# A change to a kernel

A Trainium2 kernel in raw Bass. Each change is traced through the code before it is run; then its result is given, and at the end why.

## The inputs

From the reference program:

~~~python
D_MODEL = 1024
BATCH = 1
SEQ = 2048
DEPTH = 1
DEC_BATCH = 8
DEC_SEQ = 16
PAST_LEN = 256
CHUNK = 64
LEFT_CHUNKS = 8
LEFT_CONTEXT = LEFT_CHUNKS * CHUNK
MIX_WIDTH = D_MODEL
HEAD_DIM = 64
ATT_WIDTH = MIX_WIDTH // 2
RWKV_WIDTH = MIX_WIDTH - ATT_WIDTH
ATT_HEADS = ATT_WIDTH // HEAD_DIM
RWKV_HEADS = RWKV_WIDTH // HEAD_DIM
MAX_REL_DIST = 128
DECAY_LORA = 64
ICLR_LORA = 64
RMS_EPS = 1e-6
GN_EPS = 64e-5
ATT_COLS = 4 * ATT_WIDTH
RWKV_SHIFT_COLS = 3 * RWKV_WIDTH + DECAY_LORA + ICLR_LORA
IN_COLS = ATT_COLS + RWKV_SHIFT_COLS + RWKV_WIDTH
kernel_name = 'hymba_chunkattn_rwkv7_stream_step'
F32 = jnp.float32
_drawn_inputs = setup_inputs
def setup_inputs(seed: int = 0) -> dict:
    key = jax.random.key(seed)
    ks = jax.random.split(key, 24)
    n = lambda i, shape: jax.random.normal(ks[i], shape, F32)
    win = min(LEFT_CONTEXT, PAST_LEN)
    return {
        'x_prompt': n(0, (BATCH, SEQ, D_MODEL)),
        'x_sample': n(1, (DEC_BATCH, DEC_SEQ, D_MODEL)),
        'cache_attn_k': n(2, (DEPTH, DEC_BATCH, ATT_HEADS, win, HEAD_DIM)),
        'cache_attn_v': n(3, (DEPTH, DEC_BATCH, ATT_HEADS, win, HEAD_DIM)),
        'state_rwkv_wkv': 0.1 * n(4, (DEPTH, DEC_BATCH, RWKV_HEADS, HEAD_DIM, HEAD_DIM)),
        'state_rwkv_shift': n(5, (DEPTH, DEC_BATCH, 1, RWKV_SHIFT_COLS)),
        'norm_gain': 1.0 + 0.05 * n(6, (DEPTH, D_MODEL)),
        'w_in': n(7, (DEPTH, D_MODEL, IN_COLS)) * D_MODEL ** -0.5,
        'q_norm_gain': 1.0 + 0.05 * n(8, (DEPTH, HEAD_DIM)),
        'k_norm_gain': 1.0 + 0.05 * n(9, (DEPTH, HEAD_DIM)),
        'rel_pos_bias': 0.1 * n(10, (DEPTH, ATT_HEADS, 2 * MAX_REL_DIST + 1)),
        'shift_mix': jax.random.uniform(ks[11], (DEPTH, RWKV_SHIFT_COLS), F32),
        'decay_base': jax.random.uniform(ks[12], (DEPTH, RWKV_WIDTH), F32, -6.0, -1.0),
        'decay_lora_up': 0.1 * n(13, (DEPTH, DECAY_LORA, RWKV_WIDTH)),
        'iclr_base': 0.1 * n(14, (DEPTH, RWKV_WIDTH)),
        'iclr_lora_up': n(15, (DEPTH, ICLR_LORA, RWKV_WIDTH)) * ICLR_LORA ** -0.5,
        'key_remove_scale': 0.85 + 0.05 * n(16, (DEPTH, RWKV_WIDTH)),
        'key_iclr_scale': 1.0 + 0.05 * n(17, (DEPTH, RWKV_WIDTH)),
        'bonus_scale': 0.1 * n(18, (DEPTH, RWKV_HEADS, HEAD_DIM)),
        'out_norm_gain': 1.0 + 0.05 * n(19, (DEPTH, RWKV_WIDTH)),
        'out_norm_bias': 0.01 * n(20, (DEPTH, RWKV_WIDTH)),
        'w_out': n(21, (DEPTH, MIX_WIDTH, D_MODEL)) * MIX_WIDTH ** -0.5,
    }
def setup_inputs(seed=0):
    import zlib
    import numpy as np
    out = dict(_drawn_inputs(seed))
    spreads = {}
    factors = {'q_norm_gain': 8.0, 'rel_pos_bias': 8.0, 'out_norm_gain': 3.085, 'out_norm_bias': 23.124}
    for name, (base, spread) in spreads.items():
        noise = np.random.default_rng([zlib.crc32(name.encode()), seed]).standard_normal(out[name].shape)
        drawn = base * np.exp(spread * noise) if base else spread * noise
        out[name] = __import__('jax').numpy.asarray(drawn.astype(out[name].dtype))
    for name, factor in factors.items():
        out[name] = (out[name] * factor).astype(out[name].dtype)
    return out
~~~

## The kernel

This version passes the check below. Parts that the changes do not touch are left out, as marked.

~~~python
import math
from contextlib import ExitStack
import concourse.bass as bass
from concourse import mybir
F32 = mybir.dt.float32
F32R = mybir.dt.float32r
ACT = mybir.ActivationFunctionType
ALU = mybir.AluOpType
AX_X = mybir.AxisListType.X
P = 128
D = 1024
KT = D // P
HD = 64
H = 8
PAIRS = H // 2
AW = H * HD
# ... lines 17 to 20 left out
SLOTS = 5
WIN = SLOTS * P
# ... lines 23 to 25 left out
CH = 64
# ... lines 27 to 39 left out
def clear_semaphores(nc, held):
    with nc.Block() as block:
        @block.gpsimd
        def _(pool):
            numbers = sorted(sem.num for sem in held)
            first = numbers[0]
            for now, after in zip(numbers, numbers[1:] + [None]):
                if after != now + 1:
                    pool.sem_clear(range(first, now + 1))
                    first = after
# ... lines 50 to 56 left out
XS_BLOCKS, V_BLOCKS = (0, 1, 2, 3, 4, 5, 6, 7, 12), (8, 9, 10, 11)
XS_TILES = len(XS_BLOCKS)
def shift_units():
    units = []
    for g, n in enumerate(SIZES):
        blocks, values = [(g, c, None) for c in range(XS_TILES)], [(g, None, a) for a in range(n)]
        at = 5 if g == 0 else 0
# ... lines 64 to 69 left out
def shift_stores(j, before):
    return sum(q % 2 == j for q, (g, c, a) in enumerate(SHIFT_UNITS[:before]) if c is not None)
class Shared:
    def __init__(self, nc, ctx):
# ... lines 74 to 95 left out
        self.shift_w_first = [self.place("shift_w_" + n, [P, SHIFT_W0, KT, P], AT_W + i * SHIFT_W0 * D, F32R) for i, n in enumerate(("hi", "lo"))]
        self.shift_x_first = [self.place("shift_x_" + n, [P, KT, GT, P], AT_X + (2 * i + 1) * GT * D, F32R) for i, n in enumerate(("hi", "lo"))]
        self.xs = [self.place(f"xs{i}", [P, XS_TILES, P], w) for i, w in enumerate((AT_XS0, AT_XS1))]
        self.consts, self.params = self.place("consts", [P, CONST_W], AT_CONSTS), self.place("params", [P, PARAMS_W], AT_PARAMS)
        self.gate_w = [self.place("gate_w_" + n, [P, 2, KT, AW], AT_X + i * KT * D, F32R) for i, n in enumerate(("hi", "lo"))]
        self.gate_x = [self.place("gate_x_" + n, [P, KT, P], AT_GATE_X + i * D, F32R) for i, n in enumerate(("hi", "lo"))]
        self.out_w = [self.place("out_w_" + n, [P, KT, D], AT_X + i * KT * D, F32R) for i, n in enumerate(("hi", "lo"))]
        self.z_gate, self.z_att, self.z = ([self.place(f"{n}{i}", [P, 2, AW], AT_TEMP + (2 * m + i) * D) for i in range(2)]
                                           for m, n in enumerate(("z_gate", "z_att", "z")))
# ... lines 105 to 107 left out
RING = SLOTS + 1
GAIN_AT, QK_GAIN_AT, FAR_AT, K_GAIN_AT, ATT_CONST_W = 0, KT, KT + 2, KT + 2 + H, KT + 2 + H + HD
def attention_phase(nc, io, shared):
    with ExitStack() as ctx:
# ... lines 112 to 117 left out
        def bank(name, n=1):
            return ctx.enter_context(nc.psum_tensor("a_ps_" + name, [P, n * 512], F32))
        QKV = 3 * AW
        NP = 4
        OLD = WIN - P
        PAIR_W = 2 * WIN
        def at(name, shape, word, dt=F32):
            return shared.place("a_" + name, shape, word, dt)
        w_hi, w_lo = (at(n, [P, KT, QKV], AT_X + i * KT * QKV, F32R) for i, n in enumerate(("w_hi", "w_lo")))
        x_tok = at("x", [P, D], AT_XT)
        xT = [at(f"xT{i}", [P, KT, P], word) for i, word in enumerate((AT_RAW, AT_RAW + D, AT_XT + D))]
        x_hi, x_lo = ([sb(f"x_{n}0", [P, KT, P], F32R), at(f"x_{n}1", [P, KT, P], AT_XT + (2 + i) * D, F32R)]
                      for i, n in enumerate(("hi", "lo")))
        stage = at("stage", [P, 3 * QKV], AT_TEMP)
        probs = [stage[:, i * PAIR_W:(i + 1) * PAIR_W].rearrange("p (e w) -> p e w", e=2) for i in range(2)]
        pT = stage[:, 2 * PAIR_W:3 * PAIR_W].rearrange("p (e j n) -> p e j n", e=2, j=SLOTS)
# ... lines 134 to 140 left out
        rstd, row = sb("rstd", [P, DEC + 1]), sb("row", [P, P])
# ... lines 142 to 153 left out
        ps_proj, ps_s, ps_p, ps_turn, ps_out = bank("proj"), bank("s", 3), bank("p", 2), bank("turn"), bank("out")
# ... lines 155 to 180 left out
        def first_slot(t):
            return max(SLOTS - 1 - t, 0)
        def ring(t, j):
            return (t - (SLOTS - 1) + j) % RING
        @block.sync
        def _(sp):
# ... lines 187 to 205 left out
            def store_kv(t):
                rows = slice((t - 12) * P, (t - 11) * P)
# ... lines 208 to 273 left out
        def _(pool):
            nc.gpsimd.memset(ident[:], 0.0).then_inc(ident_zero, 1)
            pool.wait_ge(ident_zero, 1)
            nc.gpsimd.affine_select(out=ident[:], in_=ident[:], compare_op=ALU.not_equal, fill=1.0, base=0,
# ... lines 278 to 306 left out
            nc.gpsimd.memset(new_bias[0:CH, :, P - CH:P], MASKED).then_inc(bias_ready, 1)
# ... lines 308 to 312 left out
            nc.gpsimd.memset(old_bias[CH:P, :, 0:CH], MASKED).then_inc(bias_ready, 1)
# ... lines 314 to 325 left out
        def _(act):
# ... lines 327 to 378 left out
            def exps(t, c):
                s, lo = NP * t + c, first_slot(t)
# ... lines 381 to 383 left out
                for e in range(2):
                    nc.scalar.activation(probs[s % 2][:, e, lo * P:WIN], probs[s % 2][:, e, lo * P:WIN], ACT.Exp,
                                         bias=neg_max[s % 2][:, e:e + 1],
                                         accum_out=row_sum[t % 2][:, 2 * c + e:2 * c + e + 1]).then_inc(p_ready, 1)
            def read_pT(t, c):
                s, lo = NP * t + c, first_slot(t)
                act.wait_ge(p_turned, s + 1)
                wait(act, pv_done, s)
                if lo < SLOTS - 1:
                    nc.scalar.activation(pT[:, :, lo:SLOTS - 1, :].rearrange("p e j n -> p e (j n)"),
                                         ps_p[:].rearrange("p (e n) -> p e n", e=2)[:, :, lo * P:OLD], ACT.Copy)
                nc.scalar.activation(pT[:, :, SLOTS - 1, :], ps_newest, ACT.Copy).then_inc(pT_ready, 1)
            def read_oT(t):
                act.wait_ge(pv_done, NP * (t + 1))
                wait(act, o_turned, t)
                nc.scalar.activation(oT[:], ps_out[:].rearrange("p (c n) -> p c n", c=NP), ACT.Copy).then_inc(oT_ready, 1)
# ... lines 400 to 463 left out
        def _(dve):
# ... lines 465 to 481 left out
            def bias_and_max(t, c):
                s, lo = NP * t + c, first_slot(t)
# ... lines 484 to 488 left out
                if lo * P < OLD:
                    nc.vector.scalar_tensor_tensor(out=out[:, :, lo * P:OLD], in0=ps_old[:, :, lo * P:OLD], scalar=SCALE,
                                                   in1=old_bias[:, 2 * c:2 * c + 2, lo * P:OLD], op0=ALU.mult,
# ... lines 492 to 494 left out
                nc.vector.tensor_reduce(neg_max[s % 2], out[:, :, lo * P:WIN], AX_X, ALU.max, negate=True).then_inc(max_ready, 1)
# ... lines 496 to 536 left out
                scale_qk(t + 1, 1)
                bias_and_max(t, 3)
            split_shift_w()
            normalise(TILES - 2)
            invert(TILES - 1)
            for k in range(4):
                split_shift_x(k)
            normalise(TILES - 1)
        @block.tensor
        def _(pe):
            def first_projection():
                pe.wait_ge(x_hi_ready, 1)
                pe.wait_ge(x_lo_ready, 1)
                for k in range(KT):
                    pe.wait_ge(w_lo_ready, k + 1)
                    for g in range(3):
                        for i, (a, w) in enumerate(((x_hi, w_hi), (x_hi, w_lo), (x_lo, w_hi))):
                            mm = nc.tensor.matmul(ps_s[:, g * 512:(g + 1) * 512], a[0][:, k, :], w[:, k, g * AW:(g + 1) * AW],
                                                  start=(k == 0 and i == 0), stop=(k == KT - 1 and i == 2))
                        if k == KT - 1:
                            mm.then_inc(proj_ready, 1)
            def projection(n):
                for g in range(3):
                    for k in range(KT):
                        for i, (a, w) in enumerate(((x_hi, w_hi), (x_hi, w_lo), (x_lo, w_hi))):
                            if k == 0 and i == 0:
                                if g == 0:
                                    pe.wait_ge(x_hi_ready, n + 1)
                                    pe.wait_ge(x_lo_ready, n + 1)
                                if n > 1 or g > 0:
                                    pe.wait_ge(proj_read, 3 * n + g)
                            mm = nc.tensor.matmul(ps_proj[:], a[n % 2][:, k, :], w[:, k, g * AW:(g + 1) * AW],
                                                  start=(k == 0 and i == 0), stop=(k == KT - 1 and i == 2))
                            if k == KT - 1 and i == 2:
                                mm.then_inc(proj_ready, 1)
                            yield
            def turn_qk(n, g):
                pe.wait_ge(qk_scaled, 2 * n + g + 1)
                wait(pe, qkT_ready, 2 * n + g)
                if g == 0:
                    wait(pe, out_ready, n - 2)
                for c in range(NP):
                    last = nc.tensor.transpose(ps_turn[:, c * P:(c + 1) * P], qk[:, g, c * P:(c + 1) * P], ident[:])
                last.then_inc(qk_turned, 1)
            def scores(t, c):
                s, lo = NP * t + c, first_slot(t)
                if c == 0:
                    pe.wait_ge(qkT_ready, 2 * t + 2)
                    if t == 0:
                        pe.wait_ge(proj_read, 3)
                wait(pe, new_biased, s)
                wait(pe, old_biased, s - NP)
                wait(pe, pT_ready, s - 1)
                def product(e, a, b, out):
                    half, r = slice(e * HD, (e + 1) * HD), ring(t, a)
                    return nc.tensor.matmul(out, qT[t % 2][half, c, :], kT[half, c, r:r + b - a, :].rearrange("p j n -> p (j n)"),
                                            start=True, stop=True)
                product(0, SLOTS - 1, SLOTS, ps_new[:, 0, :]).then_inc(new_scored, 1)
                cut = next((j for j in range(lo + 1, SLOTS - 1) if ring(t, j) == 0), SLOTS - 1)
                for a, b in ((lo, cut), (cut, SLOTS - 1)):
                    for e in (1, 0):
                        if a < b:
                            product(e, a, b, ps_old[:, e, a * P:b * P])
                pe.wait_ge(new_scored, s + 1)
                product(1, SLOTS - 1, SLOTS, ps_new[:, 1, :]).then_inc(scored, 1)
            def turn_probs(t, c):
                s, lo = NP * t + c, first_slot(t)
                pe.wait_ge(p_ready, 2 * s + 2)
                wait(pe, pT_ready, s)
                for e in range(2):
                    for j in range(lo, SLOTS):
                        if j < SLOTS - 1:
                            nc.tensor.transpose(ps_p[:, e * 512 + j * P:e * 512 + (j + 1) * P], probs[s % 2][:, e, j * P:(j + 1) * P], ident[:])
                pe.wait_ge(new_biased, min(s + 2, NP * TILES))
                for e in range(2):
                    last = nc.tensor.transpose(ps_newest[:, e, :], probs[s % 2][:, e, OLD:WIN], ident[:])
                last.then_inc(p_turned, 1)
            def weigh_values(t, c):
                lo = first_slot(t)
                pe.wait_ge(pT_ready, NP * t + c + 1)
                if c == 0:
                    pe.wait_ge(proj_read, 3 * (t + 1))
                    wait(pe, oT_ready, t)
                for j in range(lo, SLOTS):
                    for e in range(2):
                        h = 2 * c + e
                        mm = nc.tensor.matmul(ps_out[e * HD:(e + 1) * HD, c * P:(c + 1) * P],
                                              v[:, ring(t, j), h * HD:(h + 1) * HD], pT[:, e, j, :],
                                              start=(j == lo), stop=(j == SLOTS - 1))
                mm.then_inc(pv_done, 1)
            def turn_o(t):
                pe.wait_ge(oT_ready, t + 1)
                pe.wait_ge(qkT_ready, min(2 * (t + 2), 2 * DEC) + 2)
                wait(pe, out_ready, t if t == TILES - 1 else 0)
                for c in range(NP):
                    last = nc.tensor.transpose(ps_turn[:, c * P:(c + 1) * P], oT[:, c, :], ident[:])
                last.then_inc(o_turned, 1)
            pe.wait_ge(ident_ready, 1)
            first_projection()
            ahead = projection(1)
            def fill(n):
                for _ in range(n):
                    next(ahead, None)
            fill(3 * KT)
            turn_qk(0, 0)
            turn_qk(0, 1)
            for t in range(TILES):
                if t > 0:
                    ahead = projection(t + 1)
                scores(t, 0)
                if t > 0:
                    weigh_values(t - 1, 2)
                if t > 1:
                    turn_o(t - 2)
                if t > 0:
                    turn_probs(t - 1, 3)
                fill(24 if t > 0 else 12)
                scores(t, 1)
                if t > 0:
                    weigh_values(t - 1, 3)
                turn_probs(t, 0)
                fill(24 if t > 0 else 12)
                scores(t, 2)
                weigh_values(t, 0)
                turn_qk(t + 1, 0)
                turn_probs(t, 1)
                fill(12)
                scores(t, 3)
                weigh_values(t, 1)
                turn_qk(t + 1, 1)
                turn_probs(t, 2)
                fill(12)
            weigh_values(TILES - 1, 2)
            turn_o(TILES - 2)
            turn_probs(TILES - 1, 3)
            weigh_values(TILES - 1, 3)
            turn_o(TILES - 1)
WIDTHS = (4, 8, 16, 32, 64)
def shape_constants():
    import numpy as np
    p = np.arange(P)[:, None]
    c = np.arange(P)[None, :]
    s = p % HD
    t = np.arange(HD)[None, :]
    out = {"ident": p == c, "head_ones": p // HD == c // HD, "head_of": p // HD == np.arange(2)[None, :],
           "stream_of": s // SL == np.arange(NS // 2)[None, :],
           "stream_cols": np.broadcast_to((np.arange(NS // 2)[:, None] == t // SL).reshape(1, -1), (P, NS // 2 * HD)),
           "eye": s == t, "pairs": (s // 2 == t // 2) & (s <= t)}
    for mode, size in (("p", CH), ("s", SL)):
        same = s // size == t // size
        out[f"gram_{mode}"] = np.concatenate([same & (s < t), same & (s <= t)], 1)
        out[f"run_{mode}"] = np.broadcast_to(np.arange(PAIRS * P)[None, :] % size != 0, (P, PAIRS * P))
    out["levels"] = np.concatenate([(s // w == t // w) & (s % w >= w // 2) & (t % w < w // 2) | (s == t)
                                    for w in WIDTHS], 1)
    return {k: np.ascontiguousarray(v, np.float32) for k, v in out.items()}
PARAMS = [(name, PAIRS) for name in ("decay_base", "iclr_base", "key_remove_scale", "key_iclr_scale", "bonus_scale")]
PARAMS += [("lora", AW), ("out_norm", 2 * AW // 2)]
PARAM_AT, PARAMS_W = {}, 0
for _name, _n in PARAMS:
    PARAM_AT[_name] = (PARAMS_W, _n)
    PARAMS_W += _n
CONST_AT, CONST_W = {}, 0
for _name, _v in shape_constants().items():
    CONST_AT[_name] = (CONST_W, _v.shape[1])
    CONST_W += _v.shape[1]
SHIFT_TILES = SHIFT_COLS // P
def rwkv_projection_phase(nc, io, shared):
    with ExitStack() as ctx:
        def sb(name, shape, dt=F32):
            return ctx.enter_context(nc.sbuf_tensor("j_" + name, shape, dt))
        held = []
        def sem(name):
            held.append(ctx.enter_context(nc.semaphore("j_" + name)))
            return held[-1]
        def at(name, shape, word, dt=F32):
            return shared.place("j_" + name, shape, word, dt)
        W_PARTS = ((0, SHIFT_W0, AT_W), (4, 7, AT_TEMP), (7, SHIFT_TILES, None))
        def weights(n, i):
            parts, tensors = [], []
            for a, b, word in W_PARTS:
                size, name = (b - a) * D, f"w_{n}{a}_"
                t = shared.shift_w_first[i] if a == 0 else sb(name, [P, b - a, KT, P], F32R) if word is None else at(name, [P, b - a, KT, P], word + i * size, F32R)
                parts += [t[:, c] for c in range(b - a)]
                tensors.append(t)
            first = V_BLOCKS[0] - W_PARTS[2][0]
            return parts, tensors[2][:, first:first + len(V_BLOCKS)]
        w_hi, v_w_hi = weights("hi", 0)
        out = [sb(f"out{i}", [P, GT * P]) for i in range(2)]
        w_lo, v_w_lo = weights("lo", 1)
        v_prev, v_share = at("v_prev", [P, AW], AT_TEMP + 6 * D), sb("v_share", [P, AW])
        v_raw = [shared.shift_x[:, 3, 4 * i:4 * i + 4, :].rearrange("p k n -> p (k n)") for i in range(2)]
        w_raw, xT = shared.raw, shared.shift_x
        x_hi, x_lo = ([shared.shift_x_first[m], at(f"x_{n}1", [P, KT, GT, P], AT_X + 2 * m * GT * D, F32R)] for m, n in enumerate(("hi", "lo")))
        (gate_hi, gate_lo), (gate_x_hi, gate_x_lo) = shared.gate_w, shared.gate_x
        xs_first, r_consts, r_params = shared.xs, shared.consts, shared.params
        part = [sb(f"part{i}", [P, 1 + GT * P]) for i in range(2)]
        shift_in, rest = sb("shift_in", [P, SHIFT_TILES, 1 + NS]), sb("rest", [P, SHIFT_TILES])
        last_cols = sb("last_cols", [P, SHIFT_TILES, 2 + NS])
        ps = [ctx.enter_context(nc.psum_tensor(f"j_ps{i}", [P, GT * P], F32)) for i in range(2)]
        w_loaded, x_loaded = shared.shift_w_loaded, shared.shift_x_loaded
        w_hi_ready, w_lo_ready = shared.shift_w_hi, shared.shift_w_lo
        mix_loaded, rest_ready, last_zero = sem("mix_loaded"), sem("rest_ready"), sem("last_zero")
        x_hi_ready, x_lo_ready = shared.shift_x_hi, shared.shift_x_lo
        projected, parted, mixed = ([sem(f"{n}{i}") for i in range(2)] for n in ("projected", "parted", "mixed"))
        stored, last_stored = shared.xs_stored, shared.shift_stored
        v_zero, v_set_up, v_raw_stored, v_prev_loaded = sem("v_zero"), sem("v_set_up"), sem("v_raw_stored"), sem("v_prev_loaded")
        v_copied, v_less, v_shared, v_mixed, v_stored = sem("v_copied"), sem("v_less"), sem("v_shared"), sem("v_mixed"), shared.v_stored_by_token
        GROUPS = len(SIZES) - 1
        ctx.callback(clear_semaphores, nc, held)
        block = ctx.enter_context(nc.Block())
        def tiles_of(g):
            return SIZES[g]
        def first(g):
            return sum(SIZES[:g])
        def prompt_cols(g):
# ... lines 752 to 754 left out
        first_unit = [next(q for q, unit in enumerate(SHIFT_UNITS) if unit[0] == g) for g in range(len(SIZES))] + [len(SHIFT_UNITS)]
# ... lines 756 to 765 left out
        def tile_of(g, a):
            return first(g) + a
        def mixes(q):
            return sum(unit[1] is not None and i % 2 == q % 2 for i, unit in enumerate(SHIFT_UNITS[:q]))
# ... lines 770 to 778 left out
        def _(sp):
            def load_w(b):
                sp.dma_start(w_raw[b % 2][:].rearrange("p k n -> p (k n)"), io["w_shift"][W_ORDER[b]]).then_inc(w_loaded[b % 2], 16)
            def load_x(g):
                n = tiles_of(g)
                sp.dma_start(xT[:, 0:n].rearrange("p a k n -> p a (k n)"),
                             io["xT"][first(g):first(g) + n].rearrange("a p k n -> p a (k n)")).then_inc(x_loaded, 16)
# ... lines 786 to 801 left out
            def store_v(t):
                sp.wait_ge(v_mixed, t + 1)
                for n in range(2):
                    tokens = slice(n * CH, (n + 1) * CH)
                    rows = v_raw[t % 2][tokens].rearrange("l (c g d) -> l c g d", g=2, d=HD)
                    for g in range(2):
                        sp.dma_start(io["v_tok"][t, g * CH:(g + 1) * CH, n * PAIRS * HD:(n + 1) * PAIRS * HD].rearrange("l (c d) -> l c d", d=HD),
# ... lines 809 to 865 left out
        def _(pool):
# ... lines 867 to 871 left out
            for q, (g, c, a) in enumerate(SHIFT_UNITS):
# ... lines 873 to 884 left out
        def _(act):
# ... lines 886 to 896 left out
            def store(q):
                g, c, a = SHIFT_UNITS[q]
                n = tiles_of(g)
                if c is not None:
                    act.wait_ge(mixed[q % 2], mixes(q) + 1)
                    act.dma_start(io["xs_T"][c, :, first(g) * P:(first(g) + n) * P], out[q % 2][:, 0:n * P]).then_inc(stored[q % 2], 16)
# ... lines 903 to 1006 left out
        def _(pe):
            for g in range(GROUPS + 1):
                n = tiles_of(g)
                for q, m, c, a, j, i in units(g):
# ... lines 1011 to 1017 left out
                    for k in range(KT):
                        if m == 0:
                            pe.wait_ge(x_lo_ready, KT * g + k + 1)
                        for e in range(3):
                            if c is not None:
                                b = XS_BLOCKS[c]
                                w, x = ((w_hi, x_hi), (w_lo, x_hi), (w_hi, x_lo))[e]
                                mm = nc.tensor.matmul(ps[j][:, 0:n * P], w[b][:, k, :], x[g % 2][:, k, 0:n, :].rearrange("p a n -> p (a n)"),
                                                      start=(k == 0 and e == 0), stop=(k == KT - 1 and e == 2))
                            else:
                                x, w = ((x_hi, v_w_hi), (x_hi, v_w_lo), (x_lo, v_w_hi))[e]
                                mm = nc.tensor.matmul(ps[j][:].rearrange("p (c n) -> p c n", c=len(V_BLOCKS)), x[g % 2][:, k, a, :], w[:, :, k, :],
                                                      start=(k == 0 and e == 0), stop=(k == KT - 1 and e == 2))
                    mm.then_inc(projected[j], 1)
def merged(*runs):
    at = [next(r, None) for r in runs]
    while any(a is not None for a in at):
        i = min((a, i) for i, a in enumerate(at) if a is not None)[1]
        at[i] = next(runs[i], None)
def rwkv_phase(nc, io, shared):
    with ExitStack() as ctx:
# ... lines 1039 to 1053 left out
        NCH = P // CH
        UNITS = NCH * PAIRS
        NB = NS // NCH
        def at(name, shape, word, dt=F32):
# ... lines 1058 to 1063 left out
        sig, acc, inv_g, a_gate, kk, kk_n, fac, kmod, bmul, rk, bt, kt, w_temp = (at(n, [P, PW], AT_TEMP + i * PW) for i, n in enumerate(TEMPS))
# ... lines 1065 to 1068 left out
        late = sb("late", [P, 4 * NCH * PAIRS * 2 * CH])
        LATE = NCH * PAIRS * 2 * CH
        def second(i, part=0, parts=1):
            size = LATE // parts
            return late[:, i * LATE + part * size:i * LATE + (part + 1) * size]
        ar = [sb("ar", [P, PAIRS, NCH, 2, CH])[:], second(0).rearrange("p (c n k l) -> p c n k l", c=PAIRS, n=NCH, k=2)]
        g_last = sb2("g_last", [P, PAIRS, NS])
        v_tok, v_swap, k_swap, b_tok = (sb2(n, [P, UNITS, HD]) for n in ("v_tok", "v_swap", "k_swap", "b_tok"))
        km, bm = ([sb(n, [P, UNITS, 2, CH])[:], second(i).rearrange("p (m k l) -> p m k l", m=UNITS, k=2)]
                  for i, n in ((1, "km"), (2, "bm")))
        bonus = sb2("bonus", [P, UNITS])
        z_mat, y_mat = ([sb(n, [P, UNITS, CH])[:], second(3, i, 2).rearrange("p (m l) -> p m l", m=UNITS)]
                        for i, n in enumerate(("z_mat", "y_mat")))
        w_mat = w_temp[:].rearrange("p (m l) -> p m l", m=UNITS)
        z_cross, y_cross = at("z_cross", [P, PAIRS, CH], AT_XS1 + XS_TILES * P + PW + P)[:], at("y_cross", [P, PAIRS, CH], AT_SPARE - PAIRS * CH)[:]
# ... lines 1084 to 1097 left out
        OF_AR = PAIRS * 2 * NB * CH
# ... lines 1099 to 1105 left out
        ps_level, ps_s = ctx.enter_context(nc.psum_tensor("r_ps_level", [P, NCH * 512], F32)), bank("s")
        ps_rhs, ps_y, ps_gate = bank("rhs"), bank("y"), bank("gate")
        def const(name, mode=None):
# ... lines 1109 to 1119 left out
        def level_cols(n, c):
            return slice(n * 512 + c * CH, n * 512 + (c + 1) * CH)
# ... lines 1122 to 1137 left out
        def pair_cols(c):
            return slice(c * P, (c + 1) * P)
        def half(i):
            return slice(i * HD, (i + 1) * HD)
        def unit(n, c):
            return n * PAIRS + c
        def cols(n, c):
            return slice(unit(n, c) * HD, (unit(n, c) + 1) * HD)
        def chunk(n):
            return slice(n * CH, (n + 1) * CH)
        def units_of(n):
            return slice(n * PAIRS, (n + 1) * PAIRS)
        def cols_of(n):
            return slice(n * PAIRS * HD, (n + 1) * PAIRS * HD)
# ... lines 1152 to 1180 left out
        def place(name):
            for b, order in enumerate(JOB_ORDER):
                for i, (n, off) in enumerate(order):
# ... lines 1184 to 1221 left out
        OUT_X = tuple(slice(j * 512, (j + 1) * 512) for j in range(2))
        def out_bank(j):
            return ps_job[0] if j else ps_gate
        gate_blocks = [(j, slice(k, k + 2)) for j in range(2) for k in range(0, KT, 2)]
# ... lines 1226 to 1237 left out
        def tiles(eng, front, back, mix=nothing, tail=nothing, gates=nothing, first_gates=nothing, out=nothing):
# ... lines 1239 to 1256 left out
        def runs(ap, mode):
            n, size = (NCH, CH) if mode == "p" else (NS, SL)
# ... lines 1259 to 1270 left out
        def _(sp):
# ... lines 1272 to 1299 left out
            def load_go(n, gate_loaded, att_loaded):
                rows, b = slice(n * P, (n + 1) * P), n % 2
# ... lines 1302 to 1361 left out
            def mix(t, u, mode):
# ... lines 1363 to 1367 left out
                load_xs(t, u, slice(4, CT), xs_loaded)
                yield 24.7
                past(sp, t - 1, "rhat")
                load_xs(t, u, slice(0, 4), r_loaded)
# ... lines 1372 to 1381 left out
            def tail(t, u, mode):
                yield 24.8 if t < DEC - 2 else 20.5 if mode == "p" else 45.5 - LAST_TAIL
                need(sp, t, "out")
                for n in range(NCH):
                    rows = io["o_rwkv"][t * P + n * CH:t * P + (n + 1) * CH, :].rearrange("l (c g d) -> g l c d", g=2, d=HD)
                    for g in range(2):
                        sp.dma_start(rows[g], y_tok[half(g), cols_of(n)].rearrange("p (c d) -> p c d", c=PAIRS)).then_inc(o_stored, 16)
            def back(t, u, mode):
                if mode == "s":
# ... lines 1391 to 1393 left out
                    for n in range(NCH):
                        yield 45 + n
                        sp.wait_ge(dec_state, n + 1)
                        now = slice(n * NB, (n + 1) * NB)
# ... lines 1398 to 1404 left out
        def _(pool):
# ... lines 1406 to 1413 left out
            def mix(t, u, mode):
# ... lines 1415 to 1418 left out
                if t == 0:
# ... lines 1420 to 1423 left out
                    nc.gpsimd.memset(first_run[:].rearrange("p (n l) -> p n l", l=CH)[:, :, 0], 0.0).then_inc(run_ready, 1)
# ... lines 1425 to 1494 left out
            def split_x(t):
                wait(pool, gate_written, 2 * t)
                for i in range(2):
                    ks = slice(4 * i, 4 * i + 4)
# ... lines 1499 to 1518 left out
        def _(act):
# ... lines 1520 to 1627 left out
            def split_x(t):
                act.wait_ge(gate_x_loaded[t % 2], 16 * (t // 2 + 1))
                wait(act, x_hi_read, t)
                for i in range(2):
                    ks = slice(4 * i, 4 * i + 4)
# ... lines 1633 to 1712 left out
        def _(dve):
# ... lines 1714 to 1742 left out
            def scaled(u, kind, x, shifted, mode):
                g = runs(g_run, mode)
                size = CH if mode == "p" else SL
# ... lines 1746 to 1752 left out
            def front(t, u, mode):
# ... lines 1754 to 1782 left out
                nc.vector.tensor_copy(g_last[u][:, :, 0:k], runs(g_run, mode)[:, :, :, CH if mode == "p" else SL]).then_inc(ready["g_last"], 1)
# ... lines 1784 to 1801 left out
            def back(t, u, mode):
                L = LEVELS[mode]
                for l in range(L):
                    level = repeated(const("levels")[:, l * CH:(l + 1) * CH], UNITS)
# ... lines 1806 to 1826 left out
                else:
# ... lines 1828 to 1830 left out
                    stream_cols = const("stream_cols").rearrange("p (o b l) -> p o b l", o=1, b=NB).broadcast_to([P, 2, NB, CH])
                    for n in range(NCH):
# ... lines 1833 to 1835 left out
                        for c in range(PAIRS):
                            src = ar[u][:, c, n].rearrange("p k (o l) -> p k o l", o=1).broadcast_to([P, 2, NB, CH])
                            nc.vector.tensor_tensor(ar_of[:, c], src, stream_cols, ALU.mult).then_inc(ar_masked, 1)
                if mode == "s":
                    need(dve, t, "g_last")
                    dve.wait_ge(states_loaded, 16)
                    for n in range(NCH):
                        yield (28, 43)[n]
                        dve.wait_ge(dec_written, n + 1)
                        now = slice(n * NB, (n + 1) * NB)
                        for i, ps in enumerate((ps_s[:], ps_streams)):
# ... lines 1847 to 1942 left out
        def _(pe):
# ... lines 1944 to 2010 left out
            def back(t, u, mode):
# ... lines 2012 to 2087 left out
                def to_streams(n):
# ... lines 2089 to 2095 left out
                    for tok, of, swap in ((k_swap, v_of, True), (b_tok, u_of, False)):
                        for c in range(PAIRS):
                            ps, at = (ps_s[:], ps_streams)[c // 2], slice((c % 2) * NB * HD, (c % 2 + 1) * NB * HD)
# ... lines 2099 to 2145 left out
            def gate_products(t, j, first, n):
                for i in range(first, first + n):
# ... lines 2148 to 2157 left out
                    mm = nc.tensor.matmul(ps_gate[:], x[:, k, :], w[:, j, k, :], start=i == 0, stop=i == 3 * KT - 1)
                    if j == 1 and i == 2 * KT - 1:
                        mm.then_inc(x_hi_read, 1)
                if first + n == 3 * KT:
                    mm.then_inc(gate_written, 1)
            def gates(t, u, mode):
                for j, blocks in enumerate(GATE_BLOCKS):
                    first = 0
                    for key, n in blocks:
                        yield key
                        gate_products(t, j, first, n)
                        first += n
# ... lines 2170 to 2173 left out
            def out(t, u, mode):
# ... lines 2175 to 2184 left out
                def products(n, j, b):
                    for i in range(4 * b, 4 * b + 4):
# ... lines 2187 to 2195 left out
                        mm = nc.tensor.matmul(out_bank(j)[:], a[n][:, k, :], w[:, k, OUT_X[j]], start=i == 0, stop=i == 3 * KT - 1)
                    if b == 5:
                        mm.then_inc(y_summed, 1)
# ... lines 2199 to 2215 left out
                for b, key in enumerate(OUT_AT):
# ... lines 2217 to 2222 left out
def output_phase(nc, io, shared):
    with ExitStack() as ctx:
# ... lines 2225 to 2228 left out
        DK = PAST // P
        DW = PAST + P
# ... lines 2231 to 2234 left out
        def at(name, shape, word, dt=F32):
            return shared.place("o_" + name, shape, word, dt)
        (w_hi, w_lo), g_tok, o_tok, z = shared.out_w, shared.z_gate, shared.z_att, shared.z
        z_hi, z_lo = ([shared.gate_x[m]] + [at(f"z_{n}{i}", [P, KT, P], AT_W + (2 * m + i) * D, F32R) for i in range(2)] for m, n in enumerate(("hi", "lo")))
        x_tok, y_tok = ([at(f"{n}{i}", [P, D], AT_W + (6 + 2 * m + i) * D) for i in range(2)] for m, n in enumerate(("x", "y")))
# ... lines 2240 to 2245 left out
        probs, pT = sb("probs", [P, DW]), sb("pT", [P, DK + 1, P])
# ... lines 2247 to 2251 left out
        ps_y = [ctx.enter_context(nc.psum_tensor(f"o_ps_y{i}", [P, D], F32)) for i in range(2)]
        ps_s = ctx.enter_context(nc.psum_tensor("o_ps_s", [P, 512], F32))
# ... lines 2254 to 2273 left out
        def _(sp):
            def load_go(n):
                wait(sp, z_ready, n - 1)
                rows = slice((n + TILE0) * P, (n + TILE0 + 1) * P)
# ... lines 2278 to 2339 left out
        def _(pool):
            nc.gpsimd.memset(ident[:], 0.0).then_inc(ident_zero, 1)
            pool.wait_ge(ident_zero, 1)
            nc.gpsimd.affine_select(out=ident[:], in_=ident[:], compare_op=ALU.not_equal, fill=1.0, base=0,
# ... lines 2344 to 2347 left out
        def _(act):
# ... lines 2349 to 2359 left out
            def read_pT(b):
                act.wait_ge(p_turned, b + 1)
                wait(act, pv_done, b)
                nc.scalar.activation(pT[:], ps_s[:, 0:DW].rearrange("p (s n) -> p s n", n=P), ACT.Copy).then_inc(pT_ready, 1)
# ... lines 2364 to 2373 left out
        def _(dve):
# ... lines 2375 to 2383 left out
            def add(t, j):
# ... lines 2385 to 2387 left out
                cols = slice(j * 512, (j + 1) * 512)
                dve.wait_ge(y_summed, 2 * t + j + 1)
                nc.vector.tensor_tensor(y_tok[t % 2][:, cols], ps_y[t % 2][:, cols], x_tok[t % 2][:, cols], ALU.add).then_inc(y_ready, 1)
            def place_queries():
                dve.wait_ge(new_loaded, 16 * 6)
                dve.wait_ge(q_zero, 1)
                for i in range(2):
                    half = slice(i * HD, (i + 1) * HD)
# ... lines 2396 to 2438 left out
        def _(pe):
# ... lines 2440 to 2446 left out
            def products(t, j, k):
                cols = slice(j * 512, (j + 1) * 512)
                for i, (a, w) in enumerate(((z_hi, w_hi), (z_hi, w_lo), (z_lo, w_hi))):
                    mm = nc.tensor.matmul(ps_y[t % 2][:, cols], a[t % 3][:, k, :], w[:, k, cols], start=(k == 0 and i == 0),
                                          stop=(k == KT - 1 and i == 2))
                if k == KT - 1:
                    mm.then_inc(y_summed, 1)
# ... lines 2454 to 2470 left out
            def weigh_values(b):
                pe.wait_ge(pT_ready, b + 1)
                wait(pe, o_ready, b)
                for s in range(DK + 1):
                    for c in range(PAIRS):
                        cols = slice(c * P, (c + 1) * P)
                        vs = v_c[b % 3][:, s, cols] if s < DK else v_n[:, cols]
                        last = nc.tensor.matmul(ps_o[c * G2:(c + 1) * G2, 0:P], pT[:, s, c * G2:(c + 1) * G2], vs,
# ... lines 2479 to 2517 left out
def laid_out(inputs):
# ... lines 2519 to 2532 left out
    v_cols = slice(V_BLOCKS[0] * P, V_BLOCKS[0] * P + AW)
# ... lines 2534 to 2555 left out
def as_returned(r):
# ... lines 2557 to 2561 left out
    v_cols = slice(V_BLOCKS[0] * P, V_BLOCKS[0] * P + AW)
# ... lines 2563 to 2586 left out
~~~

## The check

Each version is built for the chip and then run in the instruction-level simulator with its race detector on. The run must end, and the outputs must be finite and agree with the reference within bounds. A version can fail by a data race, a semaphore race, a deadlock, NaN or inf, wrong values, a read of memory that it has not written, or a refusal by the build. The simulator fills memory that was never written with NaN and refuses most reads of bytes that still belong to an earlier tile.

## Change 1, to the kernel above

~~~diff
--- before.py
+++ after.py
@@ -617,12 +617,19 @@
                 if c == 0:
                     pe.wait_ge(proj_read, 3 * (t + 1))
                     wait(pe, oT_ready, t)
-                for j in range(lo, SLOTS):
-                    for e in range(2):
-                        h = 2 * c + e
-                        mm = nc.tensor.matmul(ps_out[e * HD:(e + 1) * HD, c * P:(c + 1) * P],
-                                              v[:, ring(t, j), h * HD:(h + 1) * HD], pT[:, e, j, :],
-                                              start=(j == lo), stop=(j == SLOTS - 1))
+                every, first, last = slice(0, P), slice(0, CH), slice(CH, P)
+                whole = (every, every),
+                order = [(j, whole) for j in range(lo, SLOTS)]
+                if lo == 0:
+                    order = [(1, whole), (0, ((every, first), (last, last))), (SLOTS - 1, ((first, first), (every, last)))]
+                    order += [(j, whole) for j in range(2, SLOTS - 1)]
+                for i, (j, parts) in enumerate(order):
+                    for keys, q in parts:
+                        for e in range(2):
+                            h = 2 * c + e
+                            mm = nc.tensor.matmul(ps_out[e * HD:(e + 1) * HD, c * P + q.start:c * P + q.stop],
+                                                  v[keys, ring(t, j), h * HD:(h + 1) * HD], pT[keys, e, j, q],
+                                                  start=i == 0, stop=i == len(order) - 1)
                 mm.then_inc(pv_done, 1)
             def turn_o(t):
                 pe.wait_ge(oT_ready, t + 1)
~~~

### Trace

**Step 1. The hunk.** There is one hunk, in `weigh_values(t, c)` on the tensor queue. The loop over slots `j` and heads `e` becomes a loop over `order`. For `lo == 0` the slot order is 1, 0, 4, 2, 3, and slots 0 and 4 are each cut into two products by key and query halves. It touches `ps_out` (one bank), `v`, `pT` and the `start`/`stop` flags. The waits on `pT_ready`, `proj_read` and `oT_ready`, and the increment of `pv_done`, keep their places. No semaphore is added.

**Step 2. Names and the short windows.** `whole = (every, every),` has a trailing comma, so it is a tuple holding one pair, and `for keys, q in parts` unpacks it. `first` and `last` are locals of this function; the `last` of `turn_qk`, `turn_probs` and `turn_o` is another function's local.

For t=0, `first_slot(0)` is 4 and `order` is `[(4, whole)]`; i=0 carries both start and stop. For t=3, `lo` is 1 and the slots run 1, 2, 3, 4. Up to t=3 the products equal the old ones: `c * P + q.start : c * P + q.stop` gives `c*128 : c*128+128`. The new branch is first taken at t=4, in `weigh_values(4, 0)`.

**Step 3. Are the dropped quarters really the masked ones?** `old_bias[CH:P, :, 0:CH]` is set to MASKED: queries 64..127 do not see keys 0..63 of slot 0. The pair `(every, first), (last, last)` leaves out exactly that quarter. `new_bias[0:CH, :, P - CH:P]` is MASKED: queries 0..63 do not see keys 64..127 of the newest slot. The pair `(first, first), (every, last)` leaves out that quarter. `pT` has keys on partitions and queries in its last dimension, since it copies transposes of `probs` (queries on partitions). The value of MASKED is in lines left out, but the quarters agree. Slots 1, 2 and 3 stay whole. The set of products is arithmetically right.

**Step 4. Accumulation flags.** At t=4, c=0, i=0 is slot 1, whole, for e=0 and e=1. The output is 64 partitions by 128 columns for each e, with `start=True`. It clears the bits of the bank over quadrants 0-1 for e=0 and 2-3 for e=1, then sets them on columns 0..127. The later half-width products find those bits set and add. For c=1 the start clears the bits of the same bank, but c=0's group has ended; only its bits are lost, not its data. The last entry is slot 3, whole, with stop. Could a half-width product come first and leave columns without a start? No: `order[0]` is `(1, whole)`.

**Step 5. Operand legality.** `v[keys, ...]` and `pT[keys, ...]` share the same start partition: 0 with 128 or 64 rows, or 64 with 64 rows. Output partitions start at 0 or 64. Contraction over 64 rows from partition 64 is already used by `scores`, through `half = slice(e * HD, (e + 1) * HD)`. The output is at most 128 columns within one 512-word bank. `ring(4, 0)` is 0 and `ring(4, 4)` is 4. At t=4 `read_pT` has lo=0 and fills slots 0..3 plus slot 4 before `pT_ready`, so every byte read has been written.

**Step 6. The queue order of the cut products.** For t=4, c=0, after slot 1 the tensor queue holds the following.

- slot 0, `(every, first)`: K=128, e=0 and e=1, columns 0..63.
- slot 0, `(last, last)`, e=0: rows 64..127, output partitions 0..63, columns 64..127.
- the same, e=1: rows 64..127, output partitions 64..127.
- slot 4, `(first, first)`, e=0: rows 0..63, output partitions 0..63, columns 0..63.
- the same, e=1: rows 0..63, output partitions 64..127.
- slot 4, `(every, last)`: K=128, columns 64..127.

The question is whether the row-64 products and the row-0 products that follow can be in the array at the same time. They occupy disjoint row groups. The Trainium skill's page on TensorE says that tiles with distinct row groups run concurrently, starting about 4 ns apart. One 64-column product streams for far longer: 64/2.4 is about 27 ns even warm.

So `(last, last)`, e=0 at row tile 64 and `(first, first)`, e=0 at row tile 0 overlap, with only the e=1 product between them. Both write `ps_out`, the same bank, partitions 0..63, quadrants 0 and 1. The e=1 pair does the same in quadrants 2 and 3.

**Step 7. Does queue order close it?** The skill's PSUM page states that different row tiles may not access one PSUM bank at the same time, and that software must synchronise them. It reports two TensorE writes from different row tiles of one tiling mode into one bank and quadrant as a `PSUM_COLLISION`. Both products here are 64 rows by 64 columns, so the mode is the same. Writing disjoint columns does not help, because the conflict goes by bank and quadrant. Matmuls that start and end in program order can still be streaming together, so issue order does not separate them.

What could separate them is a wait. The loop body holds none: between the two parts stands only the next trip of `for keys, q in parts`.

**Step 8. How the same file handles this elsewhere.** In `scores`, `product(0, SLOTS - 1, SLOTS, ps_new[:, 0, :])` uses rows 0..63 and `product(1, ..., ps_new[:, 1, :])` uses rows 64..127, with adjacent outputs of `ps_new`. Between them the code has `.then_inc(new_scored, 1)` and `pe.wait_ge(new_scored, s + 1)`, a tensor-queue wait on the tensor engine's own product. The older slots go to `ps_old[:, e, ...]`; its declaration is left out. The new code in `weigh_values` has no counterpart to that wait. The old loop always contracted over all 128 rows, so no two row tiles ever met in `ps_out`. That property is what the cut removes.

**Step 9. Remaining places.** `mm.then_inc(pv_done, 1)` sits on slot 3, e=1, the last product in program order, so readers of `ps_out` still wait for the whole group. The count stays one per (t, c), which matches `read_oT`'s `NP * (t + 1)` and `read_pT`'s `wait(act, pv_done, s)`. No deadlock arises. The bytes of `pT` left unread do no harm.

**Step 10. Weighing.** Masks, flags, indices and semaphore counts hold. The fault is the adjacent pair of half-height products from row tiles 64 and 0 into the same bank and quadrants of `ps_out`, with nothing ordering them. It is first met in `weigh_values(4, 0)` and returns for each later tile and pair. The forecast is a data race in the form of a PSUM bank conflict between two tensor writes. The remaining doubt is whether the detector treats two products of one queue with disjoint columns as a conflict; the `new_scored` wait suggests that it does.

Verdict before the run: it fails with a data race (chance of passing: 13 in 100).

### Result

The version failed with a data race.

~~~text
PsumBankConflict: PSUM bank conflict (core 0): PE WRITE(a_ps_out) and the earlier PE WRITE(a_ps_out) both use PSUM bank 7, partitions 0-31, and nothing orders them: the earlier instruction is PE instruction #703 and engine PE is only synchronized with PE instructions through #695. PSUM collision: two Tensor Engine matmuls from different row tiles (stationary operands at SBUF partitions 64 and 0, tiling mode 64x64) write the same PSUM bank quadrant (partitions 0-63 and 0-63) without ordering. The PE array runs different row tiles of one tiling mode concurrently; on trn2 this is NRT error 1004 (PSUM_COLLISION) at 4 or more fp32 columns per matmul and silently wrong sums at 1-2 columns.
Prior Instruction I-3506 :  PE Matmult out=[dt.float32@a_ps_out_set+64:[[512, 64], [1, 64]]] in=[dt.float32@a_stage_80_set+297536:[[4608, 64], [1, 64]], dt.float32@a_v_set+196608:[[3072, 64], [1, 64]]] start_tensor_calc=False stop_tensor_calc=False tile_size=(64, 64) tile_position=(64, 0) 
Current Instruction I-3508 :  PE Matmult out=[dt.float32@a_ps_out_set:[[512, 64], [1, 64]]] in=[dt.float32@a_stage_80_set+3072:[[4608, 64], [1, 64]], dt.float32@a_v_set+2048:[[3072, 64], [1, 64]]] start_tensor_calc=False stop_tensor_calc=False tile_size=(64, 64) tile_position=(0, 0) 
~~~

## Trying a fix

Steps 6 and 7 found this fault. Instruction I-3506 is slot 0's `(last, last)` product for e=0, tile position (64, 0). I-3508 is slot 4's `(first, first)` product for e=0, position (0, 0). Both write bank 7 of `a_ps_out`; a tensor-queue wait is missing.

~~~diff
--- before.py
+++ after.py
@@ -153,4 +153,5 @@
         qk_ss, qk_rstd = small[:, 32:48], small[:, 48:64]
         ps_proj, ps_s, ps_p, ps_turn, ps_out = bank("proj"), bank("s", 3), bank("p", 2), bank("turn"), bank("out")
+        halved = sem("halved")
         ps_old = ps_s[:, 0:2 * OLD].rearrange("p (e n) -> p e n", e=2)
         ps_new = ps_s[:, 2 * OLD:2 * WIN].rearrange("p (e n) -> p e n", e=2)
@@ -631,4 +632,7 @@
                                                   v[keys, ring(t, j), h * HD:(h + 1) * HD], pT[keys, e, j, q],
                                                   start=i == 0, stop=i == len(order) - 1)
+                    if j == 0:
+                        mm.then_inc(halved, 1)
+                        pe.wait_ge(halved, NP * (t - (SLOTS - 1)) + c + 1)
                 mm.then_inc(pv_done, 1)
             def turn_o(t):
~~~

Slot 0 occurs once per call from t=4, so the counts run 1, 2, 3 in call order and the wait covers both heads' row-64 products before slot 4 starts. The next call's row-64 products already follow `pT_ready`, whose copy waited on `pv_done`. The masked quarters stay skipped. The risk is the helper `sem`, likely among the left-out lines with its clearing list, as in `rwkv_projection_phase`; that weighs little. Chance of passing: 88 in 100.

The patched version passed the check.

The run confirms that the wait on `halved` removes the conflict in every call that cuts slots; it was not run on a chip. The patch cures the fault and keeps both skipped quarters. It gives up the overlap of slot 0's row-64 products with slot 4's first products. `sem` was a guess at left-out lines: the build shows that it exists, not that it lists `halved` for clearing. The printed lines show no other place to mend.

## Why change 1 failed

The rule that decides the case is on the Trainium skill's PSUM page and again in the message: matmuls of different row tiles in one tiling mode may not write one bank quadrant unordered. Before the change each product contracted over all 128 keys, so a single row tile wrote `ps_out` and queue order was enough. A chip would be harmed: the page gives error 1004 at 4 or more fp32 columns, and these products write 64 (not run on a chip).

The trace in hindsight. The forecast was right, by the right cause. Steps 6 and 7 decided it, apart from one detail. Step 7 says that between the two parts stands only the next trip of `for keys, q in parts`. The two products belong to slots 0 and 4, so the next trip of the outer loop `for i, (j, parts) in enumerate(order)` stands between them; it holds no wait either, so the conclusion is the same. The doubt in step 10, whether the checker objects to two products of one queue with disjoint columns, is settled: it does. The patched version supplies the wait that step 8 found missing, after the pattern of `new_scored`, and it passed. Step 3 left the value of MASKED to omitted lines, and step 8 left the declaration of `ps_old` there; neither bears on the verdict.

To carry over. When a full-height matmul is cut into contraction halves, check each pair of products at different row tiles: if both write one PSUM bank quadrant in one tiling mode, they need a wait or an explicit drain between them, even on one queue and with disjoint columns.
